# A change to a kernel

A Trainium2 kernel in raw Bass. Each change is traced through the code before it is run; then its result is given, and at the end why.

## The inputs

From the reference program:

~~~python
D_MODEL = 1024
BATCH = 1
SEQ = 256
DEPTH = 2
N_EVEN = (DEPTH + 1) // 2
N_ODD = DEPTH // 2
EPS = 1e-6
GLA_HEADS = 4
GLA_DK = 64
GLA_DV = 128
GLA_RANK = 16
GLA_TAU = 16.0
GLA_CHUNK = 64
GLA_QK = GLA_HEADS * GLA_DK
GLA_V = GLA_HEADS * GLA_DV
SWA_HEADS = 8
SWA_KV_HEADS = 2
SWA_HEAD_DIM = 64
SWA_GROUP = SWA_HEADS // SWA_KV_HEADS
WINDOW = 128
SWA_BLOCK = 128
SWA_Q = SWA_HEADS * SWA_HEAD_DIM
SWA_KV = SWA_KV_HEADS * SWA_HEAD_DIM
N_BUCKETS = 32
MAX_DISTANCE = 128
IN_SPLITS = (GLA_QK, GLA_QK, GLA_V, GLA_V, GLA_RANK, SWA_Q, SWA_KV, SWA_KV)
IN_COLS = GLA_QK + GLA_QK + GLA_V + GLA_V + GLA_RANK + SWA_Q + SWA_KV + SWA_KV
MIX_OUT = GLA_V + SWA_Q
POOL_WINDOWS = (2, 4, 8, 16)
POOL_GROUP = D_MODEL // 4
D_FF = 4 * D_MODEL
DEPTH_2 = 1
PLE_DIM = 256
MOBA_HEADS = 8
MOBA_HEAD_DIM = D_MODEL // 16
MOBA_WIDTH = MOBA_HEADS * MOBA_HEAD_DIM
MOBA_BLOCK = 256
MOBA_TOPK = 3
MOBA_Q_CHUNK = 64
RET_HEADS = 4
RET_HEAD_DIM = D_MODEL // 8
RET_CHUNK = 256
def setup_inputs(seed=0):
    out = dict(first_inputs(seed))
    for name, value in second_inputs(seed + 1).items():
        if name != "x":
            out[name + "_2"] = value
    return out
def setup_inputs(seed=0):
    import zlib
    import numpy as np
    out = dict(_drawn_inputs(seed))
    spreads = {}
    factors = {'gla_b_gate': 6.075,
     'gla_norm_w': 5.666,
     'attn_sinks': 8.0,
     'attn_norm_2': 3.161,
     'ret_norm_2': 7.448,
     'ffn_norm_2': 11.904,
     'conv_b_2': 31.371,
     'ple_norm_2': 200.0,
     'final_norm_2': 23.822,
     'p_2': 8.0,
     'w_ple_2': 8.0,
     'w_ple_gate_2': 8.0}
    for name, (base, spread) in spreads.items():
        noise = np.random.default_rng([zlib.crc32(name.encode()), seed]).standard_normal(out[name].shape)
        drawn = base * np.exp(spread * noise) if base else spread * noise
        out[name] = __import__('jax').numpy.asarray(drawn.astype(out[name].dtype))
    for name, factor in factors.items():
        out[name] = (out[name] * factor).astype(out[name].dtype)
    return out
~~~

## The kernel

This version passes the check below. Parts that the changes do not touch are left out, as marked.

~~~python
from contextlib import ExitStack
import concourse.bass as bass
from concourse import mybir
P = 128
F32 = mybir.dt.float32
F32R = mybir.dt.float32r
I32 = mybir.dt.int32
ALU = mybir.AluOpType
ACT = mybir.ActivationFunctionType
AX_X = mybir.AxisListType.X
S = 256
D = 1024
DT = D // P
COLS = 256
KT = 8
# ... lines 16 to 32 left out
N_IN2, N_OUT2, N_FFN, N_FDOWN, N_PLE, N_PLEG = 78, 92, 96, 118, 130, 131
N_ALL = 135
FDOWN_KT = (8, 8, 6)
U_POOL, U_UP, U_IN2, U_OUT2, U_FFN, U_PLE, U_PLEG = 29, (13, 33), 49, 63, 67, 89, 93
C_ID, C_ANTI, C_HOT, C_MASK, C_DIST, C_DECAY, C_CNT = 0, 128, 256, 384, 512, 768, 1792
C_ALL = C_CNT + 4 * POOL_PAD
V_NORM, V_ADAB, V_FINAL, V_ATTN2, V_FFN2, V_PLE2, V_FINAL2 = 0, 32, 128, 136, 144, 152, 160
V_RET, V_PSCALE, V_CONVB, V_GLAW, V_BGATE, V_CONVW, V_C = 168, 172, 180, 202, 203, 205, 271
V_ALL = 279
# ... lines 42 to 44 left out
def spread(ap, n):
    return bass.AP(ap.tensor, ap.offset, [list(ap.ap[0]), [0, n], *[list(x) for x in ap.ap[1:]]])
# ... lines 47 to 53 left out
def build(nc, x, c, norm_w, ada_w, ada_b, attn_w_in, gla_w_gate, gla_b_gate, gla_norm_w, attn_sinks,
# ... lines 55 to 73 left out
    GLR_COL = 1536
    ctx = ExitStack()
    with ctx:
        def sb(name, shape, dt=F32, scope=ctx):
            return scope.enter_context(nc.sbuf_tensor(name, shape, dt))
        def sem(name):
            return ctx.enter_context(nc.semaphore(name))
# ... lines 81 to 88 stand in the diff
        HN = [sb(f"HN{s}", [P, 2, S]) for s in range(2)]
        sq_sum = sb("sq_sum", [P, 2, S])
        sq = sb("sq", [P, 2, S])
        ln_ms = sb("ln_ms", [P, S])
        rstd = sb("rstd", [P, S])
        ones = sb("ones", [P, P])
        eps6 = sb("eps6", [P, 1])
# ... lines 96 to 98 left out
        V = sb("V", [P, V_ALL])
# ... lines 100 to 137 left out
        with ExitStack() as gated:
            f_hi = sb("f_hi", [P, F2T, S], F32R, gated)
            f_lo = sb("f_lo", [P, F2T, S], F32R, gated)
            UP = sb("UP", [P, 2, 2 + S], F32, gated)
# ... lines 142 to 144 left out
            SG = sb("SG", [P, 2, S], F32, gated)
# ... lines 146 to 176 left out
        G = [ctx.enter_context(nc.psum_tensor(f"G{n}", [P, 512], F32)) for n in range(4)]
        A = [ctx.enter_context(nc.psum_tensor(f"A{n}", [P, 512], F32)) for n in range(4)]
        def halves(bank):
            return bank[:, :].rearrange("p (t s) -> p t s", t=2)
        def sems(*names):
            return [sem(n) for n in names]
        consts_in, vecs_in, x_in, small_in, glr_in, table_out, table_in, decay_in, p_in, out_done = sems(
            "consts_in", "vecs_in", "x_in", "small_in", "glr_in", "table_out", "table_in", "decay_in",
            "p_in", "out_done")
        raw_full = sems(*(f"raw_full{n}" for n in range(RAW)))
        ada_full = sems(*(f"ada_full{n}" for n in range(3)))
        early_full = sems(*(f"early_full{n}" for n in range(6)))
        hi_done, lo_done, block_used, ada_used = sems("hi_done", "lo_done", "block_used", "ada_used")
        g_free = sems(*(f"g_free{n}" for n in range(4)))
        a_full = sems(*(f"a_full{n}" for n in range(4)))
        a_free = sems(*(f"a_free{n}" for n in range(4)))
        down_half, down_free0, down_free1 = sems("down_half", "down_free0", "down_free1")
        dve_step, act_step, pe_step = sems("dve_step", "act_step", "pe_step")
        norm_ready, hhi_ready, h_ready, ssq_ready, rstd_ready, ms5_scaled = sems(
            "norm_ready", "hhi_ready", "h_ready", "ssq_ready", "rstd_ready", "ms5_scaled")
        acc_clear, mod_ready, setup_ready, c_sigmoid = sems("acc_clear", "mod_ready", "setup_ready", "c_sigmoid")
        g_split, g_ready, max_ready, prob_ready, prob_scaled, mix_ready = sems(
            "g_split", "g_ready", "max_ready", "prob_ready", "prob_scaled", "mix_ready")
        z_ready, decay_ready, exp_ready, gla_ready, osq_ready, ors_ready = sems(
# ... lines 201 to 208 stand in the diff
        def take(name, bank):
            USE[name] = (bank, uses[bank])
            uses[bank] += 1
        def take_attention(r, v):
            if v < ATT_UNITS:
                take(f"scores{r}{v}", v % 2)
            if 1 <= v <= ATT_UNITS:
# ... lines 216 to 246 left out
        def bank_empty(pe, name):
# ... lines 248 to 250 left out
            return A[bank]
        def bank_done(name, ins):
            ins.then_inc(a_full[USE[name][0]], 1)
        def bank_full(eng, name):
            bank, before = USE[name]
            eng.wait_ge(a_full[bank], before + 1)
            return A[bank]
        def bank_read(name, ins):
            ins.then_inc(a_free[USE[name][0]], 1)
        def bank_was_read(eng, name):
            bank, before = USE[name]
            eng.wait_ge(a_free[bank], before + 1)
        SPLIT = {"n0": 0, "mix0": 1, "n1": 2, "pool": 3, "n3": 4, "n5": 5, "mix1": 6, "n6": 7, "n7": 8}
        NORMED = {"n0": 0, "n1": 1, "pool": 2, "n3": 3, "n5": 4, "n6": 5, "n7": 6}
        def k_tiles(n):
            return FDOWN_KT[(n - N_FDOWN) % 3] if N_FDOWN <= n < N_PLE else KT
        block = ctx.enter_context(nc.Block())
        @block.sync
        def _(sp):
            def load(n, src, i=0):
                if n >= RAW:
                    sp.wait_ge(lo_done, n - RAW + 1 + i * 4)
                sp.dma_start(raw[n % RAW][:, 0:k_tiles(n), :], src).then_inc(raw_full[n % RAW], 16)
            with nc.allow_non_contiguous_dma(reason="weight blocks"):
                sp.dma_start(C[:, 0:C_DECAY], shape_consts[:, 0:C_DECAY]).then_inc(consts_in, 16)
                sp.dma_start(C[:, C_DECAY:], shape_consts[:, C_CNT:C_ALL]).then_inc(consts_in, 16)
                rows = [(norm_w.rearrange("l s (t p) -> (l s t) p", p=P), 32, 0, 0),
                        (ada_b.rearrange("l s (t p) -> (l s t) p", p=P), 96, 0, 32)]
                at = 0
# ... lines 280 to 287 left out
                for r, count, slot, at in rows:
                    sp.dma_start(vrows[at:at + count, slot, :], r).then_inc(vecs_in, 16)
                sp.dma_start(x_rows, x[0].rearrange("(k p) d -> p k d", p=P)).then_inc(x_in, 16)
                sp.dma_start(rb[:, :], rel_bias).then_inc(small_in, 16)
                sp.dma_start(w_gla[:, :], gla_w_gate[0]).then_inc(small_in, 16)
                sp.dma_start(sinks[:, :], bass.AP(attn_sinks.tensor, attn_sinks.offset, [[0, P], [1, HEADS]])
                             ).then_inc(small_in, 16)
                sp.dma_start(g_raw[:, :, :], w_in[:, :, GLR_COL:GLR_COL + 16]).then_inc(glr_in, 16)
                bank_was_read(sp, "table")
                sp.dma_start(scratch.ap(), t8[:, :]).then_inc(table_out, 16)
                sp.wait_ge(table_out, 16)
                sp.dma_start(hankel[:, :, :],
                             bass.AP(scratch, 0, [[1, P], [HANKEL, HEADS], [1, S]])).then_inc(table_in, 16)
                for j, col in enumerate(ATTN_COLS):
                    if 1 <= j < RAW:
                        sp.wait_ge(ada_used, (14, 16, 17)[j - 1])
# ... lines 304 to 316 left out
                for j in range(14):
                    load(N_IN2 + j, w_in2[:, :, j * COLS:(j + 1) * COLS])
                    if j == 4:
                        sp.wait_ge(h_ready, 4 * SPLIT["n5"] + 1)
                        sp.dma_start(DECAY, shape_consts[:, C_DECAY:C_CNT].rearrange(
                            "p (h s) -> p h s", h=4)).then_inc(decay_in, 16)
                for j in range(4):
                    load(N_OUT2 + j, w_out2[:, :, j * COLS:(j + 1) * COLS])
                with sp.Fori(0, 5) as i:
                    for j in range(4):
                        w = w_up2 if j % 2 == 0 else w_gate2
                        load(N_FFN + j, w[:, :, bass.ds(i * 2 * COLS + (j // 2) * COLS, COLS)], i)
                for j in (20, 21):
                    w = w_up2 if j % 2 == 0 else w_gate2
                    load(N_FFN + j, w[:, :, 10 * COLS:11 * COLS])
                sp.wait_ge(h_ready, 4 * SPLIT["n6"] + 1)
                sp.dma_start(p_rows[:, :, :], p_2[0, 0].rearrange("(k p) d -> p k d", p=P)).then_inc(p_in, 16)
                for g in range(4):
                    for j in range(3):
                        load(N_FDOWN + 3 * g + j,
                             w_down2[:, j * KT:j * KT + FDOWN_KT[j], g * COLS:(g + 1) * COLS])
                sp.wait_ge(lo_done, N_PLE - RAW + 1)
                sp.dma_start(raw[N_PLE % RAW][:, :, :].rearrange("p (k g) n -> p k (g n)", k=2), w_ple
                             ).then_inc(raw_full[N_PLE % RAW], 16)
                for j in range(4):
                    load(N_PLEG + j, w_pleg[:, :, j * COLS:(j + 1) * COLS])
                for k in range(2):
                    sp.wait_ge(rows_dve, k + 1)
                    sp.wait_ge(rows_act, k + 1)
                    sp.dma_start(out[0, k * P:(k + 1) * P, :], orow[:, k, :]).then_inc(out_done, 16)
                sp.wait_ge(out_done, 32)
        @block.gpsimd
        def _(pool):
            def load(m, slot, k, part):
                pool.dma_start(ada_raw[slot][:, :], ada[m][:, k, part * D:(part + 1) * D]).then_inc(
                    ada_full[slot], 16)
            for t in range(3 * DT):
                part, k = first_block(t)
                if t == 3:
                    pool.wait_ge(vecs_in, 16 * 14)
                if 3 <= t < 9:
                    pool.dma_start(early[t - 3], ada[0][:, k, part * D:(part + 1) * D]).then_inc(
# ... lines 359 to 363 left out
            def load_at(m, part, i):
                pool.dma_start(ada_raw[part][:, :],
                               ada[m][:, bass.ds(i, 1), part * D:(part + 1) * D].rearrange(
                                   "p a n -> p (a n)")).then_inc(ada_full[part], 16)
            for m in (1, 2):
                for part in range(3):
                    pool.wait_ge(ada_used, 3 * DT * m + part - 2)
# ... lines 371 to 375 left out
                with pool.Fori(1, DT) as i:
                    for part in range(3):
                        pool.wait_ge(ada_used, i * 3 + (3 * DT * m + part - 2))
                        load_at(m, part, i)
            with pool.Fori(0, DT) as i:
                for part in range(2):
                    pool.wait_ge(ada_used, i * 2 + (9 * DT + part - 1))
# ... lines 383 to 387 left out
        def _(pe):
# ... lines 389 to 393 left out
            def block_ready(n, i=0):
                pe.wait_ge(lo_done, n + 1 + i * 4)
            def g_empty(u, i=0):
                if u >= 4:
                    pe.wait_ge(g_free[u % 4], u // 4 + i)
            def feature_tile(n, dst, cols, kts, hi, lo, start=True, stop=True, split=None):
                for a, (kb, ka) in enumerate(kts):
                    if split and a % 2 == 0:
                        pe.wait_ge(h_ready, 4 * SPLIT[split] + a // 2 + 1)
                    last = product(dst, w_hi[n % 2][:, kb, cols], w_lo[n % 2][:, kb, cols],
                                   hi[:, ka, :], lo[:, ka, :], start and a == 0, stop and a == len(kts) - 1)
                return last
            def feature_block(n, u, split=None, i=0, order=range(KT)):
                block_ready(n, i)
                g_empty(u, i)
                for m in range(2):
# ... lines 410 to 415 stand in the diff
                    pe.matmul(dst, h_hi[:, t, toks], w_hi[n % 2][:, t, cols], start=t == 0, stop=False)
                    pe.matmul(dst, h_hi[:, t, toks], w_lo[n % 2][:, t, cols], start=False, stop=False)
                    last = pe.matmul(dst, h_lo[:, t, toks], w_hi[n % 2][:, t, cols], start=False,
                                     stop=t == KT - 1)
                return last
            def token_block(n, u):
                block_ready(n)
                g_empty(u)
                for k in range(2):
                    last = token_tile(n, halves(G[u % 4])[:, k, :], k, slice(0, COLS))
                last.then_inc(block_used, 1)
            def mean_square(norm, squares=sq_sum):
                pe.wait_ge(ssq_ready, SQUARES[norm])
                dst = bank_empty(pe, f"ms{norm}")
                for m in range(2):
                    last = pe.matmul(dst[:, 0:S], ones[:, :], squares[:, m, :], start=m == 0, stop=m == 1)
                bank_done(f"ms{norm}", last)
# ... lines 433 to 445 left out
            def attention(r, v):
# ... lines 447 to 458 left out
                if 1 <= v <= ATT_UNITS:
# ... lines 460 to 462 left out
                    for e in range(2):
                        for k in range(w % 2 + 1):
                            at = (2 * e + k) * P
# ... lines 466 to 504 left out
            last = feature_tile(0, G[0][:, 0:S], slice(0, P), [(k, k) for k in range(KT)], h_hi, h_lo,
                                split="n0")
# ... lines 507 to 549 left out
            for m in range(2):
                for k in range(2):
                    at = (2 * m + k) * P
# ... lines 553 to 585 left out
            for m in range(2):
                dst = bank_empty(pe, f"go{m}")
                for e in range(2):
                    h = 2 * m + e
                    for k in range(2):
                        at = e * S + k * P
                        last = pe.matmul(dst[:, at:at + P], GV[:, k, h * P:h * P + P], AM[:, k, h, :],
                                         start=True, stop=False, skip_group_check=True)
                        for ch in range(max(2 * k, 1), 2 * k + 2):
                            at = e * S + ch * 64
# ... lines 596 to 607 left out
            def up(layer):
                with pe.Fori(0, 4) as i:
                    for j in range(4):
                        feature_block(N_UP[layer] + j, U_UP[layer] + j, i=i,
                                      split=("n1", "n3")[layer] if j == 0 else None)
            def down(layer):
                with pe.Fori(0, 4) as i:
                    for j in range(4):
# ... lines 616 to 618 left out
                        for m in range(2):
                            if j == 0:
                                pe.wait_ge((down_free0, down_free1)[m], i + (5 * layer + 1))
# ... lines 622 to 626 left out
                        last.then_inc(block_used, 1)
# ... lines 628 to 637 left out
            for g in range(4):
                g_empty(U_POOL + g)
                for m in range(2):
                    if m == 0:
                        pe.wait_ge(h_ready, 4 * SPLIT["pool"] + g + 1)
                    last = feature_tile(N_POOL, halves(G[(U_POOL + g) % 4])[:, m, :], slice(m * P, m * P + P),
                                        [(2 * g, 2 * g), (2 * g + 1, 2 * g + 1)], h_hi, h_lo)
            last.then_inc(block_used, 1)
# ... lines 646 to 666 left out
            for j in range(3, 14):
# ... lines 668 to 671 left out
                for v, blocks in ((0, (0, 2)), (2, (4,)), (4, (1, 3)), (6, (5,))):
                    if j - 3 == v:
                        for u in (U_IN2 + n for n in blocks):
                            pe.wait_ge(g_free[u % 4], u // 4 + 1)
                if j < 13:
                    attention(1, j - 3)
                if j == 12:
                    for u in range(U_IN2 + 8, U_IN2 + 12):
                        pe.wait_ge(g_free[u % 4], u // 4 + 1)
# ... lines 681 to 693 left out
            for name, src in (("rm", GG), ("rv", OSQ)):
                for m in range(2):
                    if name == "rm":
                        bank_was_read(pe, f"ro{m}")
                    else:
                        pe.wait_ge(osq_ready, 2 + m + 1)
                    dst = bank_empty(pe, f"{name}{m}")
                    bank_done(f"{name}{m}", pe.matmul(halves(dst), ones[:, :], src[:, 2 * m:2 * m + 2, :],
# ... lines 702 to 713 stand in the diff
                    block_ready(n)
                    pe.wait_ge(f_ready, (4, 8, 11)[j])
                    for m in range(2):
                        if j == 0:
                            pe.wait_ge((down_free0, down_free1)[m], 11 + g)
                        last = feature_tile(n, A[m][:, 0:S], slice(m * P, m * P + P),
                                            [(k, KT * j + k) for k in range(FDOWN_KT[j])], f_hi, f_lo,
# ... lines 721 to 723 left out
                    last.then_inc(block_used, 1)
# ... lines 725 to 729 left out
                            last = pe.transpose(dst[:, t * S + k * P:t * S + k * P + P],
                                                p_rows[:, k, t * P:t * P + P], ident)
                    bank_done("pt", last)
            pe.wait_ge(p_ready, 1)
            block_ready(N_PLE)
            for g in range(4):
                g_empty(U_PLE + g)
# ... lines 737 to 743 stand in the diff
                pe.wait_ge(fin_ready, q + 1)
                dst = bank_empty(pe, f"out{q}")
                for k in range(2):
                    for t in range(2):
                        at = (2 * k + t) * P
                        last = pe.transpose(dst[:, at:at + P], X[:, 2 * q + t, k * P:k * P + P], ident)
                bank_done(f"out{q}", last)
            for j in range(4):
                feature_block(N_PLEG + j, U_PLEG + j, split="n7" if j == 0 else None)
# ... lines 753 to 766 left out
        def _(dve):
            chain = Chain(dve, dve_step)
            ada_at = [0]
            def split_lo(n, i=0):
                k = k_tiles(n)
                dve.wait_ge(hi_done, n + 1 + i * 4)
                dve.tensor_tensor(w_lo[n % 2][:, 0:k, :], raw[n % RAW][:, 0:k, :],
                                  w_hi[n % 2][:, 0:k, :].bitcast(F32), ALU.subtract).then_inc(lo_done, 1)
            def ada_block(m, k, part, i=0):
                dve.wait_ge(ada_full[part], 16 * (DT * m + k - 1) + i * 32)
                if m < 3:
                    dve.wait_ge(ada_used, 3 * (DT * m + k) + part - 2 + i * 6)
                elif part < 2:
                    dve.wait_ge(ada_used, 9 * DT + 2 * k + part - 1 + i * 4)
# ... lines 781 to 790 left out
            def ada_first(t):
                part, k = first_block(t)
# ... lines 793 to 803 left out
                else:
                    dve.scalar_tensor_tensor(out=ada_acc[:, part, :], in0=src,
                                             scalar=c_silu[:, k:k + 1], in1=ada_acc[:, part, :],
                                             op0=ALU.mult, op1=ALU.add).then_inc(ada_used, 1)
# ... lines 808 to 835 left out
            def residual_pair(n, u, t, gate, squares=True):
                dve.wait_ge(block_used, n + 1)
                src = halves(G[u % 4])
                if gate is None:
                    ins = dve.tensor_tensor(X[:, t:t + 2, :], src, X[:, t:t + 2, :], ALU.add)
                else:
                    for m in range(2):
                        ins = dve.scalar_tensor_tensor(out=X[:, t + m, :], in0=src[:, m, :],
                                                       scalar=gate[:, t + m:t + m + 1], in1=X[:, t + m, :],
                                                       op0=ALU.mult, op1=ALU.add)
                ins.then_inc(g_free[u % 4], 1)
                if squares:
                    dve.wait_ge(g_free[u % 4], u // 4 + 1)
                    add_squares(t, t == 0)
            def clear_sums():
                dve.memset(sq_sum[:, 0, :], 0.0).then_inc(down_free0, 1)
                dve.memset(sq_sum[:, 1, :], 0.0).then_inc(down_free1, 1)
            def residual_tile(phase, n, g, m, gate, i=0):
                if m == 0:
                    dve.wait_ge(down_half, 4 * phase + g + 1 + i)
                else:
# ... lines 857 to 870 stand in the diff
                                             scalar=final_sq[:, bass.ds(at, 1)], in1=HN[1][:, m, :],
                                             op0=ALU.mult, op1=ALU.add)
                dve.tensor_tensor(sq_sum[:, m, :], sq_sum[:, m, :], sq[:, m, :], ALU.add
                                  ).then_inc(ssq_ready, 1)
            def low_pair(split, p, src, position=None, shift=None):
                position = p if position is None else position
                dve.wait_ge(hhi_ready, 4 * SPLIT[split] + position + 1)
                hi = h_hi[:, 2 * p:2 * p + 2, :].bitcast(F32)
# ... lines 879 to 885 left out
                ins.then_inc(h_ready, 1)
            def norm(split, k, gain, shift=None, roots=rstd):
                dve.wait_ge(rstd_ready, k + 1)
                for p in range(5):
                    if p < 4:
                        if p >= 2:
                            dve.wait_ge(h_ready, 4 * SPLIT[split] + p - 1)
                        for m in range(2):
                            t = 2 * p + m
                            ins = dve.scalar_tensor_tensor(out=HN[p % 2][:, m, :], in0=X[:, t, :],
                                                           scalar=gain[:, t:t + 1], in1=roots[:, :],
                                                           op0=ALU.mult, op1=ALU.mult)
                        ins.then_inc(norm_ready, 1)
                    if p >= 1:
                        dve.wait_ge(norm_ready, 4 * NORMED[split] + p)
                        low_pair(split, p - 1, HN[(p - 1) % 2][:, :, :], shift=shift)
            def norm_in_place(k, gain):
                dve.wait_ge(rstd_ready, k + 1)
# ... lines 904 to 1077 left out
            def mlp(layer):
# ... lines 1079 to 1082 left out
                with dve.Fori(0, 4) as i:
                    done = 0
                    for j in range(4):
# ... lines 1086 to 1092 left out
                        at = bass.ds(i * 8 + 2 * j, 2)
# ... lines 1094 to 1127 left out
            for g in range(5):
                if g < 4:
# ... lines 1130 to 1138 left out
                    if g >= 2:
                        dve.wait_ge(h_ready, 4 * SPLIT["pool"] + g - 1)
# ... lines 1141 to 1146 left out
                    dve.tensor_tensor(hn[:, :, 0:POOL_PAD], head, H[:, tiles, POOL_PAD:2 * POOL_PAD],
                                      ALU.subtract).then_inc(norm_ready, 1)
                if g >= 1:
                    dve.wait_ge(norm_ready, 4 * NORMED["pool"] + g)
# ... lines 1151 to 1160 left out
            dve.wait_ge(rstd_ready, 5)
            bank_read("ms5", dve.tensor_tensor(ln_ms5[:, :], src[:, 0:S], rstd[:, :], ALU.mult))
            bank_was_read(dve, "ms5")
            dve.tensor_tensor(ln_ms5[:, :], ln_ms5[:, :], rstd[:, :], ALU.mult).then_inc(ms5_scaled, 1)
# ... lines 1165 to 1184 left out
            for m in range(2):
                u = U_IN2 + 12 + m
                dve.wait_ge(g_free[u % 4], u // 4 + 1)
# ... lines 1188 to 1196 left out
            for m in range(2):
                dve.wait_ge(ors_ready, 2 + m + 1)
                mix = MIX[:, 4 + 2 * m:6 + 2 * m, :]
                for e in range(2):
                    h = 2 * m + e
                    ins = dve.scalar_tensor_tensor(out=MIX[:, 4 + h, :], in0=GG[:, h, :],
                                                   scalar=V[:, V_RET + h:V_RET + h + 1], in1=RO[:, h, :],
                                                   op0=ALU.mult, op1=ALU.mult)
                chain(ins)
                dve.tensor_tensor(mix, mix, RG[:, 2 * m:2 * m + 2, :], ALU.mult).then_inc(mix_ready, 1)
# ... lines 1207 to 1226 stand in the diff
                chain(ins)
                for tap in (1, 0):
                    for m in range(2):
                        ins = dve.scalar_tensor_tensor(out=CV[:, m, :], in0=UP[:, m, tap:tap + S],
                                                       scalar=vec(V_CONVW + tap * F2T, m), in1=CV[:, m, :],
                                                       op0=ALU.mult, op1=ALU.add)
                    if tap:
                        chain(ins)
                ins.then_inc(conv_ready, 1)
            def gated_gate(j, i=0):
                u, p = U_FFN + j, j // 2
                dve.wait_ge(gelu_ready, p + 1 + i * 2)
                dve.wait_ge(block_used, N_FFN + j + 1 + i * 4)
# ... lines 1240 to 1258 stand in the diff
                        split_lo(N_FDOWN + 3 * g + j + 2)
                for m in range(2):
# ... lines 1261 to 1277 stand in the diff
                add_squares(2 * j, j == 0)
                for t in (2 * j, 2 * j + 1):
                    ins = dve.tensor_scalar(X[:, t, :], X[:, t, :], V[:, V_FINAL2 + t:V_FINAL2 + t + 1], None,
                                            ALU.mult)
                ins.then_inc(fin_ready, 1)
            dve.wait_ge(token_rstd, 1)
# ... lines 1284 to 1290 left out
        def _(act):
            chain = Chain(act, act_step)
            def split_hi(n, i=0):
                k = k_tiles(n)
                act.wait_ge(raw_full[n % RAW], 16 * (n // RAW + 1) + i * 16)
                if n >= 2:
                    act.wait_ge(block_used, n - 1 + i * 4)
                act.activation(w_hi[n % 2][:, 0:k, :], raw[n % RAW][:, 0:k, :], ACT.Copy
                               ).then_inc(hi_done, 1)
            def root(norm):
                src = bank_full(act, f"ms{norm}")
                bank_read(f"ms{norm}", act.activation(ln_ms[:, :], src[:, 0:S], ACT.Ln, bias=eps6[:, 0:1],
                                                      scale=1.0 / D))
                bank_was_read(act, f"ms{norm}")
                act.activation(rstd[:, :], ln_ms[:, :], ACT.Exp, scale=-0.5).then_inc(rstd_ready, 1)
            def high_norm(split, shift=None):
                for p in range(4):
                    act.wait_ge(norm_ready, 4 * NORMED[split] + p + 1)
                    src = HN[p % 2]
                    if shift is None:
                        ins = act.activation(h_hi[:, 2 * p:2 * p + 2, :], src[:, :, :], ACT.Copy)
                    else:
                        for m in range(2):
                            t = 2 * p + m
                            ins = act.activation(h_hi[:, t, :], src[:, m, :], ACT.Identity,
                                                 bias=shift[:, t:t + 1])
                    ins.then_inc(hhi_ready, 1)
            def high_mix(p):
                act.activation(h_hi[:, 2 * p:2 * p + 2, :], MIX[:, 2 * p:2 * p + 2, :], ACT.Copy
                               ).then_inc(hhi_ready, 1)
            def leave(n, u, dst, scale=1.0):
                act.wait_ge(block_used, n + 1)
                act.activation(dst, halves(G[u % 4]), ACT.Copy, scale=scale).then_inc(g_free[u % 4], 1)
            def silu_parts(n, u, sigmoid, plain):
                act.wait_ge(block_used, n + 1)
                act.activation(plain, halves(G[u % 4]), ACT.Copy)
                act.activation(sigmoid, halves(G[u % 4]), ACT.Sigmoid).then_inc(g_free[u % 4], 1)
# ... lines 1328 to 1356 left out
            act.activation(c_tmp[:, :], V[:, V_C:V_C + DT], ACT.Sigmoid).then_inc(c_sigmoid, 1)
# ... lines 1358 to 1436 left out
            def mlp(layer):
                start = chain.count
                with act.Fori(0, 4) as i:
                    chain.looped = i * 4
                    for j in range(4):
                        n, u = N_UP[layer] + j, U_UP[layer] + j
                        split_hi(n + 2, i)
                        act.wait_ge(block_used, n + 1 + i * 4)
                        act.wait_ge(lo_done, n + 2 + i * 4)
                        act.activation(relu[j % 2][:, :, :], halves(G[u % 4]), ACT.Relu
                                       ).then_inc(g_free[u % 4], 1)
                        act.wait_ge(g_free[u % 4], u // 4 + 1 + i)
                        chain(act.activation(relu[j % 2][:, :, :], relu[j % 2][:, :, :], ACT.Square))
                        act.activation(u_hi[:, bass.ds(i * 8 + 2 * j, 2), :], relu[j % 2][:, :, :],
                                       ACT.Copy).then_inc(uhi_ready, 1)
# ... lines 1452 to 1463 left out
            for g in range(4):
                act.wait_ge(norm_ready, 4 * NORMED["pool"] + g + 1)
                act.activation(h_hi[:, 2 * g:2 * g + 2, :], HN[g % 2][:, :, :], ACT.Copy
                               ).then_inc(hhi_ready, 1)
            for g in range(4):
                u = U_POOL + g
                act.wait_ge(g_free[u % 4], u // 4 + 1)
# ... lines 1471 to 1480 left out
            act.activation(rstd5[:, :], ln_ms5[:, :], ACT.Exp, scale=-0.5).then_inc(rstd_ready, 1)
# ... lines 1482 to 1497 left out
            for p in range(2):
                high_mix(p)
            for m in range(2):
                src = bank_full(act, f"ro{m}")
                bank_read(f"ro{m}", act.activation(GG[:, 2 * m:2 * m + 2, :], halves(src), ACT.Copy))
            head_roots(("rv0", "rv1"), eps5)
# ... lines 1504 to 1548 stand in the diff
                leave(N_PLE, U_PLE + g, PE8[:, 2 * g:2 * g + 2, :])
            for j in range(4):
# ... lines 1551 to 1560 stand in the diff
                                 scale=1.0 / D))
            act.activation(t_rstd[:, :], t_ln[:, :], ACT.Exp, scale=-0.5).then_inc(token_rstd, 1)
            act.wait_ge(token_rstd, 1)
            for k in range(2):
                for q in (0, 1):
                    src = bank_full(act, f"out{q}")
                    ins = act.activation(orow[:, k, 2 * q * P:2 * (q + 1) * P], halves(src)[:, k, :],
                                         ACT.Identity, scale=t_rstd[:, k:k + 1])
# ... lines 1569 to 1597 left out
def kernel(**inputs):
# ... lines 1599 to 1603 left out
    arrays, args = {}, []
    for name in [*_INS, "shape_consts"]:
        a = _np.ascontiguousarray(inputs[name]) if name in inputs else shape_constants()
        arrays[f"in_{name}_dram"] = a
        args.append(nc.dram_tensor(f"in_{name}_dram", a.shape, _mybir.dt.from_np(a.dtype), kind="ExternalInput").ap())
    for i, (shape, dtype) in enumerate(_OUTS):
        dt = _mybir.dt.from_np(_np.dtype(dtype))
        args.append(nc.dram_tensor(f"out_{i}_dram", shape, dt, kind="ExternalOutput").ap())
# ... lines 1612 to 1615 left out
~~~

## The check

Each version is built for the chip and then run in the instruction-level simulator with its race detector on. The run must end, and the outputs must be finite and agree with the reference within bounds. A version can fail by a data race, a semaphore race, a deadlock, NaN or inf, wrong values, a read of memory that it has not written, or a refusal by the build. The simulator fills memory that was never written with NaN and refuses most reads of bytes that still belong to an earlier tile.

## Change 1, to the kernel above

~~~diff
--- before.py
+++ after.py
@@ -81,8 +81,12 @@
         raw = [sb(f"raw{s}", [P, KT, COLS]) for s in range(RAW)]
         w_hi = [sb(f"w_hi{s}", [P, KT, COLS], F32R) for s in range(2)]
         w_lo = [sb(f"w_lo{s}", [P, KT, COLS], F32R) for s in range(2)]
-        ada_raw = [sb(f"ada_raw{s}", [P, D]) for s in range(3)]
-        ada_acc = sb("ada_acc", [P, 3, D])
+        with ExitStack() as loads:
+            ada_raw = [sb(f"ada_raw{s}", [P, D], F32, loads) for s in range(3)]
+            ada_acc = sb("ada_acc", [P, 3, D], F32, loads)
+        e_hi = sb("e_hi", [P, DT, S], F32R)
+        e_lo = sb("e_lo", [P, DT, S], F32R)
+        e_rest = sb("e_rest", [P, 2, D])
         X = sb("X", [P, DT, S])
         h_hi = sb("h_hi", [P, DT, S], F32R)
         h_lo = sb("h_lo", [P, DT, S], F32R)
@@ -201,8 +205,8 @@
             "z_ready", "decay_ready", "exp_ready", "gla_ready", "osq_ready", "ors_ready")
         uhi_ready, u_ready, pool_normed, pool_shifted, pool_squared = sems(
             "uhi_ready", "u_ready", "pool_normed", "pool_shifted", "pool_squared")
-        pads_ready, conv_ready, gelu_ready, fhi_ready, f_ready = sems(
-            "pads_ready", "conv_ready", "gelu_ready", "fhi_ready", "f_ready")
+        conv_ready, gelu_ready, fhi_ready, f_ready = sems("conv_ready", "gelu_ready", "fhi_ready", "f_ready")
+        e6_hi, e6_ready, x_ready, sg_ready = sems("e6_hi", "e6_ready", "x_ready", "sg_ready")
         phi_ready, p_ready, fin_ready, token_ms, token_rstd, rows_dve, rows_act = sems(
             "phi_ready", "p_ready", "fin_ready", "token_ms", "token_rstd", "rows_dve", "rows_act")
         USE, uses = {}, [0] * 4
@@ -410,6 +414,27 @@
                     last = feature_tile(n, halves(G[u % 4])[:, m, :], slice(m * P, m * P + P),
                                         [(k, k) for k in order], h_hi, h_lo, split=split if m == 0 else None)
                 last.then_inc(block_used, 1)
+            def early_block(n, u, ready, steps, norms=()):
+                block_ready(n)
+                g_empty(u)
+                dst = halves(G[u % 4])
+                for ks in (range(6), range(6, 8)):
+                    for m in range(2):
+                        cols = slice(m * P, m * P + P)
+                        for k in ks:
+                            if m == 0 and k % 2 == 0:
+                                pe.wait_ge(ready, steps[k // 2])
+                            wh, wl = w_hi[n % 2][:, k, cols], w_lo[n % 2][:, k, cols]
+                            o = dst[:, m, :]
+                            pe.matmul(o, wh, e_hi[:, k, :], start=m == 0 and k == 0, stop=False,
+                                      skip_group_check=True)
+                            pe.matmul(o, wh, e_lo[:, k, :], start=False, stop=False, skip_group_check=True)
+                            last = pe.matmul(o, wl, e_hi[:, k, :], start=False, stop=k == 7,
+                                             skip_group_check=True)
+                    if ks[0] == 0:
+                        for args in norms:
+                            mean_square(*args)
+                last.then_inc(block_used, 1)
             def token_tile(n, dst, k, cols):
                 for t in range(KT):
                     toks = slice(k * P, k * P + P)
@@ -702,12 +727,19 @@
                                                       start=True, stop=True))
             for j in range(4):
                 feature_block(N_OUT2 + j, U_OUT2 + j, split="mix1" if j == 0 else None)
-            mean_square(6)
+            def gated_block(j, i=0):
+                n, u = N_FFN + j, U_FFN + j
+                block_ready(n, i)
+                g_empty(u, i)
+                for m in range(2):
+                    last = feature_tile(n, halves(G[u % 4])[:, m, :], slice(m * P, m * P + P),
+                                        [(k, k) for k in range(KT)], e_hi, e_lo)
+                last.then_inc(block_used, 1)
+            early_block(N_FFN, U_FFN, e6_ready, (1, 2, 3, 4), ((6,),))
+            gated_block(1)
             with pe.Fori(0, 5) as i:
-                for j in range(4):
-                    feature_block(N_FFN + j, U_FFN + j, i=i, split="n6" if j == 0 else None)
-            for j in (20, 21):
-                feature_block(N_FFN + j, U_FFN + j)
+                for j in range(2, 6):
+                    gated_block(j, i)
             for g in range(4):
                 for j in range(3):
                     n = N_FDOWN + 3 * g + j
@@ -737,7 +769,7 @@
                 for m in range(2):
                     last = feature_tile(N_PLE, halves(G[(U_PLE + g) % 4])[:, m, :], slice(m * P, m * P + P),
                                         [(g, 0), (4 + g, 1)], p_hi, p_lo)
-                if g == 0:
+                if g == 1:
                     mean_square(7)
             last.then_inc(block_used, 1)
             def turn_out(q):
@@ -857,14 +889,19 @@
                     dve.wait_ge(block_used, n + 1 + i * 4)
                 at = i * 2 + (2 * g + m)
                 xt = X[:, bass.ds(at, 1), :].rearrange("p a s -> p (a s)")
+                free = (down_free0, down_free1)[m]
                 if gate is None:
-                    ins = dve.tensor_tensor(xt, A[m][:, 0:S], xt, ALU.add)
+                    part = HN[0][:, m, :]
+                    dve.tensor_tensor(part, A[m][:, 0:S], rstd[:, :], ALU.mult).then_inc(free, 1)
+                    dve.wait_ge(free, 5 * phase + g + 2 + i)
+                    ins = dve.tensor_tensor(xt, part, xt, ALU.add)
+                    ins.then_inc(x_ready, 1)
+                    dve.wait_ge(x_ready, 2 * g + m + 1)
                 else:
                     ins = dve.scalar_tensor_tensor(out=xt, in0=A[m][:, 0:S], scalar=gate[:, bass.ds(at, 1)],
                                                    in1=xt, op0=ALU.mult, op1=ALU.add)
-                free = (down_free0, down_free1)[m]
-                ins.then_inc(free, 1)
-                dve.wait_ge(free, 5 * phase + g + 2 + i)
+                    ins.then_inc(free, 1)
+                    dve.wait_ge(free, 5 * phase + g + 2 + i)
                 chain(dve.tensor_tensor(sq[:, m, :], xt, xt, ALU.mult))
                 if phase == 1:
                     dve.scalar_tensor_tensor(out=HN[1][:, m, :], in0=sq[:, m, :],
@@ -1207,20 +1244,29 @@
                 dve.wait_ge(mix_ready, 2 + m + 1)
             for m in range(2):
                 low_pair("mix1", 2 + m, MIX[:, 4 + 2 * m:6 + 2 * m, :])
-            for j in range(3):
-                split_lo(N_OUT2 + j + 2)
+            def low_scaled(t, hi, lo, gain):
+                return dve.scalar_tensor_tensor(out=lo[:, t, :], in0=X[:, t, :], scalar=gain[:, t:t + 1],
+                                                in1=hi[:, t, :].bitcast(F32), op0=ALU.mult, op1=ALU.subtract)
+            for j in range(4):
+                if j < 3:
+                    split_lo(N_OUT2 + j + 2)
                 residual_pair(N_OUT2 + j, U_OUT2 + j, 2 * j, None)
-            residual_pair(N_OUT2 + 3, U_OUT2 + 3, 6, None)
-            norm("n6", 6, V[:, V_FFN2:V_FFN2 + DT])
+                dve.wait_ge(e6_hi, j + 1)
+                for t in (2 * j, 2 * j + 1):
+                    ins = low_scaled(t, e_hi, e_lo, V[:, V_FFN2:V_FFN2 + DT])
+                ins.then_inc(e6_ready, 1)
+            split_lo(N_OUT2 + 5)
+            dve.wait_ge(rstd_ready, 7)
             clear_sums()
-            dve.memset(UP[:, :, 0:2], 0.0).then_inc(pads_ready, 1)
-            split_lo(N_OUT2 + 5)
+            dve.memset(UP[:, :, 0:2], 0.0)
             def gated_up(j, i=0):
                 u = U_FFN + j
+                dve.wait_ge(block_used, N_FFN + j + 1 + i * 4)
+                dve.tensor_tensor(UP[:, :, 2:], halves(G[u % 4]), spread(rstd[:, :], 2), ALU.mult
+                                  ).then_inc(g_free[u % 4], 1)
                 dve.wait_ge(g_free[u % 4], u // 4 + 1 + i)
                 def vec(base, m):
-                    return V[:, bass.ds(i * 4 + (base + 2 * (j // 2) + m), 1)] if j < 20 else \
-                        V[:, base + 20 + m:base + 21 + m]
+                    return V[:, bass.ds(i * 4 + (base + 2 * (j // 2) + m), 1)]
                 for m in range(2):
                     ins = dve.tensor_scalar(CV[:, m, :], UP[:, m, 2:], vec(V_CONVW + 2 * F2T, m),
                                             vec(V_CONVB, m), ALU.mult, ALU.add)
@@ -1240,19 +1286,19 @@
                 dve.tensor_tensor(GU[:, :, :], halves(G[u % 4]), GU[:, :, :], ALU.mult
                                   ).then_inc(g_free[u % 4], 1)
                 dve.wait_ge(fhi_ready, p + 1 + i * 2)
-                at = bass.ds(i * 4 + 2 * p, 2) if j < 20 else slice(20, 22)
+                at = bass.ds(i * 4 + 2 * p, 2)
                 dve.tensor_tensor(f_lo[:, at, :], GU[:, :, :], f_hi[:, at, :].bitcast(F32), ALU.subtract
                                   ).then_inc(f_ready, 1)
+            for j in range(2):
+                split_lo(N_FFN + j + 2)
+                (gated_gate if j % 2 else gated_up)(j)
             start = chain.count
             with dve.Fori(0, 5) as i:
                 chain.looped = i * 4
-                for j in range(4):
+                for j in range(2, 6):
                     split_lo(N_FFN + j + 2, i)
                     (gated_gate if j % 2 else gated_up)(j, i)
             chain.looped, chain.count = 0, start + 20
-            for j in (20, 21):
-                split_lo(N_FFN + j + 2)
-                (gated_gate if j % 2 else gated_up)(j)
             for g in range(4):
                 for j in range(3):
                     if j < 2:
@@ -1261,17 +1307,24 @@
                     residual_tile(2, N_FDOWN + 3 * g + 2, g, m, None)
                     ssq[0] += 1
                 split_lo(N_FDOWN + 3 * g + 4)
+                dve.wait_ge(hhi_ready, 4 * SPLIT["n7"] + g + 1)
+                for t in (2 * g, 2 * g + 1):
+                    ins = low_scaled(t, h_hi, h_lo, V[:, V_PLE2:V_PLE2 + DT])
+                ins.then_inc(h_ready, 1)
                 if g == 0:
                     dve.wait_ge(phi_ready, 1)
                     dve.tensor_tensor(p_lo[:, :, :], p_t[:, :, :], p_hi[:, :, :].bitcast(F32), ALU.subtract
                                       ).then_inc(p_ready, 1)
-            norm("n7", 7, V[:, V_PLE2:V_PLE2 + DT])
             split_lo(N_PLE + 2)
+            dve.wait_ge(rstd_ready, 8)
             for j in range(4):
                 if j < 2:
                     split_lo(N_PLEG + j + 2)
                 u = U_PLEG + j
-                dve.wait_ge(g_free[u % 4], u // 4 + 1)
+                dve.wait_ge(block_used, N_PLEG + j + 1)
+                dve.tensor_tensor(HN[j % 2][:, :, :], halves(G[u % 4]), spread(rstd[:, :], 2), ALU.mult
+                                  ).then_inc(g_free[u % 4], 1)
+                dve.wait_ge(sg_ready, j + 1)
                 chain(dve.tensor_tensor(SG[:, :, :], SG[:, :, :], PE8[:, 2 * j:2 * j + 2, :], ALU.mult))
                 chain(dve.tensor_tensor(X[:, 2 * j:2 * j + 2, :], X[:, 2 * j:2 * j + 2, :], SG[:, :, :],
                                         ALU.add))
@@ -1504,45 +1557,48 @@
             for m in range(2):
                 act.wait_ge(mix_ready, 2 + m + 1)
                 high_mix(2 + m)
+            def high_scaled(t, hi, gain):
+                return act.activation(hi[:, t, :], X[:, t, :], ACT.Identity, scale=gain[:, t:t + 1])
             for j in range(4):
-                split_hi(N_OUT2 + j + 2)
+                if j < 3:
+                    split_hi(N_OUT2 + j + 2)
+                u = U_OUT2 + j
+                act.wait_ge(g_free[u % 4], u // 4 + 1)
+                for t in (2 * j, 2 * j + 1):
+                    ins = high_scaled(t, e_hi, V[:, V_FFN2:V_FFN2 + DT])
+                ins.then_inc(e6_hi, 1)
+            split_hi(N_OUT2 + 5)
             root(6)
-            high_norm("n6")
             act.preload_act_table(ACT.Gelu_apprx_tanh)
-            def gated_up(j, i=0):
-                u, p = U_FFN + j, j // 2
-                act.wait_ge(block_used, N_FFN + j + 1 + i * 4)
-                act.activation(UP[:, :, 2:], halves(G[u % 4]), ACT.Copy).then_inc(g_free[u % 4], 1)
             def gated_gate(j, i=0):
                 u, p = U_FFN + j, j // 2
                 act.wait_ge(conv_ready, p + 1 + i * 2)
                 act.activation(GU[:, :, :], CV[:, :, :], ACT.Gelu_apprx_tanh).then_inc(gelu_ready, 1)
                 act.wait_ge(g_free[u % 4], u // 4 + 1 + i)
-                at = bass.ds(i * 4 + 2 * p, 2) if j < 20 else slice(20, 22)
+                at = bass.ds(i * 4 + 2 * p, 2)
                 act.activation(f_hi[:, at, :], GU[:, :, :], ACT.Copy).then_inc(fhi_ready, 1)
-            act.wait_ge(pads_ready, 1)
+            for j in range(2):
+                split_hi(N_FFN + j + 2)
+            gated_gate(1)
             with act.Fori(0, 5) as i:
-                for j in range(4):
+                for j in range(2, 6):
                     split_hi(N_FFN + j + 2, i)
                     if j % 2:
                         gated_gate(j, i)
-                    else:
-                        gated_up(j, i)
-            split_hi(N_FFN + 22)
-            gated_up(20)
-            split_hi(N_FFN + 23)
-            gated_gate(21)
             act.preload_act_table_set(ROOTS)
             for g in range(4):
                 for j in range(3):
                     split_hi(N_FDOWN + 3 * g + j + 2)
+                act.wait_ge(x_ready, 2 * g + 2)
+                for t in (2 * g, 2 * g + 1):
+                    ins = high_scaled(t, h_hi, V[:, V_PLE2:V_PLE2 + DT])
+                ins.then_inc(hhi_ready, 1)
                 if g == 0:
                     src = bank_full(act, "pt")
                     bank_read("pt", act.activation(p_t[:, :, :], halves(src), ACT.Copy))
                     bank_was_read(act, "pt")
                     act.activation(p_hi[:, :, :], p_t[:, :, :], ACT.Copy).then_inc(phi_ready, 1)
             root(7)
-            high_norm("n7")
             act.preload_act_table(ACT.Sigmoid)
             split_hi(N_PLE + 2)
             for g in range(4):
@@ -1551,10 +1607,10 @@
                 if j < 2:
                     split_hi(N_PLEG + j + 2)
                 u = U_PLEG + j
-                act.wait_ge(block_used, N_PLEG + j + 1)
+                act.wait_ge(g_free[u % 4], u // 4 + 1)
                 if j:
                     act.wait_ge(ssq_ready, SQUARES[7] + j)
-                act.activation(SG[:, :, :], halves(G[u % 4]), ACT.Sigmoid).then_inc(g_free[u % 4], 1)
+                act.activation(SG[:, :, :], HN[j % 2][:, :, :], ACT.Sigmoid).then_inc(sg_ready, 1)
             act.preload_act_table_set(ROOTS)
             act.wait_ge(token_ms, 1)
             chain(act.activation(t_ln[:, :], G[(U_PLEG + 4) % 4][:, 0:2], ACT.Ln, bias=eps6[:, 0:1],
~~~

### Trace

**Step 1. Hunks in order.**
- Allocation: `ada_raw` (3 × 4 KiB) and `ada_acc` (12 KiB) move into scope `loads`, which closes at once. `e_hi`, `e_lo`, `e_rest` (8 KiB each) follow.
- Semaphores: `pads_ready` goes. `e6_hi`, `e6_ready`, `x_ready`, `sg_ready` come.
- PE: `early_block` and `gated_block` read `e_hi`/`e_lo`. `mean_square(6)` moves inside the first block. The FFN loop becomes blocks 0, 1, then `range(2, 6)` five times. `mean_square(7)` moves to g == 1.
- DVE `residual_tile`: with gate None, `A[m]` times `rstd` goes to `HN[0]`, then is added to X, with `x_ready`.
- DVE OUT2/FFN: `low_scaled` writes `e_lo`. `norm("n6", ...)` goes. `gated_up` now evacuates G into `UP`.
- DVE FDOWN/PLEG: `low_scaled` writes `h_lo` and increments `h_ready`. `norm("n7", ...)` goes. G times `rstd` goes to `HN[j % 2]`.
- ACT: `high_scaled` writes `e_hi` (inc `e6_hi`) and `h_hi` (inc `hhi_ready`). `high_norm("n6")` and `high_norm("n7")` go. Sigmoid reads HN.

**Step 2. Reused space.** 12 + 12 KiB are freed and 3 × 8 KiB taken, so the total is unchanged. `e_hi` covers `ada_raw[0:2]`; `e_lo` covers `ada_raw[2]` and the first third of `ada_acc`. ACT first writes `e_hi` after `g_free` of `U_OUT2`, incremented by DVE's `residual_pair` in layer 2. The `ada_raw` reads are DVE work for the modulations, far earlier. Some of the last `ada_acc` readers are in left-out lines, so full closure is not printed.

**Step 3. `early_block` in PSUM.** Only m == 0, k == 0 has `start`. The Trainium skill's PSUM page says that flag clears the bits of the whole 2 KiB bank, so the m == 1 half overwrites on its first matmul and accumulates afterwards. `mean_square(6)` between the passes goes to an A bank. No other `start` touches this G bank, so both sums survive.

**Step 4. OUT2 handshake.** j = 0: ACT does `split_hi(94)` and waits `g_free[3] >= 16` (u = 63). DVE does `split_lo(94)`, then `residual_pair(92)` gives 16, then it waits `e6_hi >= 1`. ACT writes tiles 0, 1 and increments. j = 3: there is no split in the loop; 97 follows it on both engines. `split_hi(97)` needs `block_used >= 96`, which block 95 gives. Block 96 needs `lo_done` 97, given by `split_lo(96)` at j = 2. This stage advances.

**Step 5. Is the deferred `rstd` right?** Up is multiplied by `rstd` before the convolution. Gate is left raw, and `f` goes through the linear down product, whose result is multiplied by `rstd` in `residual_tile`. The factor is per token, so the algebra holds. `rstd` is next overwritten by `root(7)`, after all squares of phase 2.

**Step 6. FFN loop counts.** Blocks 96, 97, then j = 2..5 with i = 0..4 give 98..117. u runs 67..88, and `U_PLE` = 89 fits. Last trip i = 4, j = 5: `at` = 16 + 4 = 20, `gelu_ready` 3 + 8 = 11. `split_lo(N_FFN + j + 2, 4)` for j = 4, 5 handles blocks 118 and 119, both with 8 k-tiles, the same as `k_tiles(102)` and `k_tiles(103)`. The chain advances 4 per trip, 20 in all, from a `start` taken after the first two blocks. The pad memset is followed on DVE by an evacuation whose `g_free` increment DVE waits for.

**Step 7. Waits attached to the removed norms.** `norm("n6")` called `low_pair`, which ended with `ins.then_inc(h_ready, 1)`, four times. `high_norm("n6")` incremented `hhi_ready` four times. Their replacements increment `e6_ready` and `e6_hi` instead. Does anything still count the old increments?

`SPLIT` is outside the diff: `"mix1": 6, "n6": 7, "n7": 8`. After `mix1` both semaphores stand at 4 × 7 = 28. SP still contains, unchanged:
`sp.wait_ge(h_ready, 4 * SPLIT["n6"] + 1)`, which is 29.
The next increment of `h_ready` is now `low_scaled(t, h_hi, h_lo, ...)` in DVE's FDOWN loop at g = 0.

**Step 8. Does that increment come without SP?** On SP the wait stands before `p_rows` and before every `load(N_FDOWN + ...)`. DVE's g = 0 increment follows `residual_tile(2, N_FDOWN + 2, ...)`, which waits for PE's down blocks 118 to 120. Those need `raw[118 % RAW]` loaded, which is behind SP's wait. ACT stalls even earlier: in the FFN loop at i = 4, j = 4, `split_hi(102, 4)` waits for the `raw_full` increment of block 118. DVE then stops at the matching `hi_done`, and PE at `lo_done` 119. The circle is SP → `h_ready` 29 → DVE g = 0 → down blocks → their loads → SP.

**Step 9. A second shortfall.** Even with the loads present, DVE waits `hhi_ready >= 4 * SPLIT["n7"] + g + 1` = 33 at g = 0. ACT has then supplied 28 + 1 = 29, and its next increment needs `x_ready` 4, from DVE's g = 1. PE's `split="n7"` wait for 33 on `h_ready` would also fall short: 28 + 4 = 32. Could a left-out line supply four more? The earlier version relied on exactly 4 per entry, n6 filling 29..32, and the diff shows every change; none adds them.

**Step 10. Remaining places.** `down_free`: `clear_sums` gives 11, g = 0 gives 12, matching the DVE wait 10 + 0 + 2 and PE's 11 + g. PLEG: DVE increments `g_free`, ACT waits for it and increments `sg_ready`, and DVE waits j + 1, which is consistent. The new operands have one PSUM input at most and legal scale columns.

**Step 11. Weighing.** The arithmetic, bank use and FFN counts hold on the printed lines. The stale n6 position in `SPLIT` and in SP's wait is certain on every schedule and is met first, before any output is written. The forecast is that SP stays at `h_ready` 29 with 28 delivered, and all engines stop near the end of the FFN loop.

Verdict before the run: it deadlocks (chance of passing: 3 in 100).

### Result

The version deadlocked.

~~~text
DeadlockException: Deadlock detected!
simulate(): machine quiescent with 7 timeline(s) still parked — deadlock:
  Core 0: DVE waits for ACT, ACT waits for SP, SP waits for DVE.
  The program has branches, so an instruction said to be still to come may never run.
  Core 0: DVE is stuck at I-6362 (TensorTensor, kernel.py:805): hi_done (Sem123) is 118 and must be >= 119. ACT I-7372 (Activation, kernel.py:1351) adds 1 on each pass of its loop, and ACT is stuck in that loop at I-7398; 18 more instructions would add to it.
  Core 0: ACT is stuck at I-7398 (RegisterAlu, just before kernel.py:1351): raw_full2 (Sem112) is 464 and must be >= 480. SP I-352 (DMACopy, kernel.py:277) would add 16, but comes 1 instruction after I-350, where SP is stuck; 4 more instructions would add to it.
  Core 0: SP is stuck at I-350 (DMACopy, kernel.py:337): h_ready (Sem147) is 28 and must be >= 29. DVE I-6473 (TensorScalarPtr, kernel.py:1248) would add 1, but comes 37 instructions after I-6362, where DVE is stuck; 3 more instructions would add to it.
  Core 0: PE is stuck at I-4012 (EventSemaphore, just before kernel.py:395): lo_done (Sem124) is 118 and must be >= 119. DVE I-6266 (TensorTensor, kernel.py:805) adds 1 on each pass of its loop, and DVE is stuck in that loop at I-6362; 18 more instructions would add to it.
  Core 0: PL is stuck at I-7538 (EventSemaphore): barrier_Pool_Activation_PE_DVE_SP_gather (Sem96) is 0 and must be >= 4. SP I-7535 (Drain, just after kernel.py:350) would add 1, but comes 23 instructions after I-350, where SP is stuck; 3 more instructions would add to it.
~~~

## Trying a fix

Steps 7 to 9 found this. SP I-350 wants `h_ready` 29 and has 28; DVE I-6473 lies behind I-6362, which wants `hi_done` 119; ACT wants `raw_full2` 480, held back by SP. A repair can retime SP's wait and move "n7" to position 7.

~~~diff
--- before.py
+++ after.py
@@ -265,5 +265,5 @@
             bank, before = USE[name]
             eng.wait_ge(a_free[bank], before + 1)
-        SPLIT = {"n0": 0, "mix0": 1, "n1": 2, "pool": 3, "n3": 4, "n5": 5, "mix1": 6, "n6": 7, "n7": 8}
+        SPLIT = {"n0": 0, "mix0": 1, "n1": 2, "pool": 3, "n3": 4, "n5": 5, "mix1": 6, "n7": 7}
         NORMED = {"n0": 0, "n1": 1, "pool": 2, "n3": 3, "n5": 4, "n6": 5, "n7": 6}
         def k_tiles(n):
@@ -334,5 +334,5 @@
                     w = w_up2 if j % 2 == 0 else w_gate2
                     load(N_FFN + j, w[:, :, 10 * COLS:11 * COLS])
-                sp.wait_ge(h_ready, 4 * SPLIT["n6"] + 1)
+                sp.wait_ge(e6_ready, 4)
                 sp.dma_start(p_rows[:, :, :], p_2[0, 0].rearrange("(k p) d -> p k d", p=P)).then_inc(p_in, 16)
                 for g in range(4):
~~~

`e6_ready` reaches 4 after the last OUT2 residual, before the FFN loop, so SP can load block 118. With "n7" at 7, DVE waits for `hhi_ready` 29 to 32 and PE for `h_ready` 29 to 32, exactly what `high_scaled` and `low_scaled` supply. The risks are the storage of `p_rows`, which is not printed, a left-out use of "n6", and a race or wrong value in the PLE stage that the deadlock hid. The printed handshakes there balance, so a pass is likely. Chance of passing: 83 in 100.

The patched version passed the check.

The check passes with both edits together, and neither was run alone; the patched version was not run on a chip. The patch cures the fault: SP waits for a count that DVE reaches without the down-weight loads. It gives up no part of the change. The new wait itself holds nothing back: `load(117)` has already waited for `lo_done` 114, which DVE reaches only after its four increments of `e6_ready`. The "n6" and "n7" entries of `NORMED` have no printed reader left and could go.

## Why change 1 failed

The deciding rule comes from the code: a wait needs increments that do not depend on it. Before the change `norm("n6", ...)` made `h_ready` rise without any down-weight load, and that protected SP's wait. The kernel should hang on a chip as well: the Trainium skill's page on debugging hangs lists unsatisfiable semaphore waits as a hang cause. No chip run was made.

The trace in hindsight. The forecast was right, by the real cause. Steps 7 and 8 decided it. Step 9's second shortfall (`hhi_ready` 29 against 33, and PE's `h_ready` 32 against 33) recounts correctly but was not reached in this run; the patched version lacks it, since `"n7": 7` lowers both first waits to 29. Step 2 rested partly on left-out `ada_acc` readers; the patched version keeps that reuse and drew no simulator objection.

To carry over. When a change removes a phase that fed a cumulative semaphore, recount every wait computed from that phase's position, including those on engines the diff leaves alone, and check whether later phases' positions must move down.
